# A change to a kernel

A Trainium2 kernel in raw Bass. Each change is traced through the code before it is run; then its result is given, and at the end why.

## The inputs

From the reference program:

~~~python
D_MODEL = 1024
BATCH = 1
SEQ = 512
DEPTH = 2
DEC_BATCH = 8
DEC_SEQ = 8
PAST_LEN = 2048
PAGE_SIZE = 128
D_MIX = D_MODEL
HEAD_DIM = 64
D_ATTN = D_MIX // 2
N_HEADS_A = D_ATTN // HEAD_DIM
ROPE_THETA = 500000.0
IDX_HEADS = 8
IDX_DIM = 64
TOPK_MAX = 256
Q_BLOCK = 128
D_POOL = D_MIX // 4
POOL_WINDOWS = (2, 4, 8, 16)
N_POOL_GROUPS = len(POOL_WINDOWS)
POOL_GROUP_DIM = D_POOL // N_POOL_GROUPS
POOL_STATE = max(POOL_WINDOWS) - 1
D_SGU = D_MIX - D_ATTN - D_POOL
SGU_HEADS = 4
SGU_HEAD_DIM = D_SGU // SGU_HEADS
CHUNK = 128
EPS = 1e-6
NEG_INF = -1e30
IN_SPLIT = (D_ATTN, D_ATTN, D_ATTN, IDX_HEADS * IDX_DIM, IDX_DIM, IDX_HEADS, D_ATTN,
            D_POOL, D_POOL, D_SGU, D_SGU, D_SGU)
IN_OFFSETS = tuple(int(o) for o in np.cumsum(IN_SPLIT)[:-1])
D_IN = int(sum(IN_SPLIT))
kernel_name = 'hybrid_dsa_pool_sgu_decode_step'
_drawn_inputs = setup_inputs
def setup_inputs(seed: int = 0) -> dict:
    key = jax.random.key(seed)
    ks = jax.random.split(key, 16)
    f32 = jnp.float32
    n_pages = PAST_LEN // PAGE_SIZE
    n_used = DEC_BATCH * n_pages
    n_pool = (n_used * 5) // 4
    page_table = jax.random.permutation(ks[0], n_pool)[:n_used].reshape(DEC_BATCH, n_pages).astype(jnp.int32)
    nrm = lambda k, s: jax.random.normal(k, s, f32)
    x_prompt = nrm(ks[1], (BATCH, SEQ, D_MODEL))
    x_sample = nrm(ks[2], (DEC_BATCH, DEC_SEQ, D_MODEL))
    cache_k = nrm(ks[3], (DEPTH, n_pool, PAGE_SIZE, N_HEADS_A, HEAD_DIM))
    cache_v = nrm(ks[4], (DEPTH, n_pool, PAGE_SIZE, N_HEADS_A, HEAD_DIM))
    cache_kidx = nrm(ks[5], (DEPTH, n_pool, PAGE_SIZE, IDX_DIM))
    state_pool = nrm(ks[6], (DEPTH, DEC_BATCH, POOL_STATE, D_POOL))
    norm_pre = 1.0 + 0.05 * nrm(ks[7], (DEPTH, D_MODEL))
    w_in = nrm(ks[8], (DEPTH, D_MODEL, D_IN)) * D_MODEL ** -0.5
    pool_w = nrm(ks[9], (DEPTH, N_POOL_GROUPS, POOL_GROUP_DIM, POOL_GROUP_DIM)) * POOL_GROUP_DIM ** -0.5
    pool_scale = 1.0 + 0.1 * nrm(ks[10], (DEPTH, D_POOL))
    sgu_w = nrm(ks[11], (DEPTH, SGU_HEADS, CHUNK, CHUNK)) * CHUNK ** -0.5
    sgu_b = 1.0 + 0.05 * nrm(ks[12], (DEPTH, SGU_HEADS, CHUNK))
    sgu_norm = 1.0 + 0.05 * nrm(ks[13], (DEPTH, D_SGU))
    w_out = nrm(ks[14], (DEPTH, D_MIX, D_MODEL)) * D_MIX ** -0.5
    norm_post = 1.0 + 0.05 * nrm(ks[15], (DEPTH, D_MODEL))
    return {'x_prompt': x_prompt, 'x_sample': x_sample, 'cache_k': cache_k, 'cache_v': cache_v,
            'cache_kidx': cache_kidx, 'state_pool': state_pool, 'page_table': page_table,
            'norm_pre': norm_pre, 'w_in': w_in, 'pool_w': pool_w, 'pool_scale': pool_scale,
            'sgu_w': sgu_w, 'sgu_b': sgu_b, 'sgu_norm': sgu_norm, 'w_out': w_out, 'norm_post': norm_post}
def setup_inputs(seed=0):
    import zlib
    import numpy as np
    out = dict(_drawn_inputs(seed))
    spreads = {}
    factors = {}
    for name, (base, spread) in spreads.items():
        noise = np.random.default_rng([zlib.crc32(name.encode()), seed]).standard_normal(out[name].shape)
        drawn = base * np.exp(spread * noise) if base else spread * noise
        out[name] = __import__('jax').numpy.asarray(drawn.astype(out[name].dtype))
    for name, factor in factors.items():
        out[name] = (out[name] * factor).astype(out[name].dtype)
    return out
~~~

## The kernel

This version passes the check below. Parts that the changes do not touch are left out, as marked.

~~~python
from contextlib import ExitStack
import numpy as np
import concourse.bass as bass
from concourse import mybir
F32 = mybir.dt.float32
I32 = mybir.dt.int32
ALU = mybir.AluOpType
ACT = mybir.ActivationFunctionType
AX_X = mybir.AxisListType.X
D = 1024
DEPTH = 2
SEQ = 512
NB, TQ = 8, 8
PAST = 2048
PAGE = 128
NPG = PAST // PAGE
H, HD = 8, 64
DA = H * HD
DP = 256
# ... lines 20 to 24 left out
P = 128
NS = NB * TQ
NROW = SEQ + NS
PT_TILES = SEQ // P
ST = PT_TILES
RTO = (ST, 0, 1, 2, 3)
KC = D // P
NC4 = DA // P
NKEY = PAST + NS
PAIRS = NB // 2
NCH = NPG // 4
RING = 8
# ... lines 37 to 44 stand in the diff
    return NS if rt == ST else P
def first_row(rt):
    return rt * P
CONST = {}
def _pack():
    parts = []
    def add(name, a):
        a = np.asarray(a, np.float32)
        a = a.reshape(a.shape[0], -1)
        full = np.zeros((P, a.shape[1]), np.float32)
# ... lines 55 to 61 left out
    for rt in range(PT_TILES):
# ... lines 63 to 103 left out
SELECTORS = np.stack([np.arange(NS)[:, None] == 16 * p + ((_ROW // NS) * TQ + _ROW % TQ)[None]
                      for p in range(NB // 2)], 1).reshape(NS, -1).astype(np.float32)
SELECTORS = np.tile(SELECTORS, (2, 1))
# ... lines 107 to 112 stand in the diff
        s.extend(("z", name, rt) for rt in tiles)
    def rope(name, *tiles):
        s.extend(("rope", name, rt) for rt in tiles)
    def turned(name, *tiles):
        s.extend(("T", name, rt) for rt in tiles)
    def pi(i):
        s.extend(("pi", i, h) for h in range(H))
    def step(name, p, j):
# ... lines 121 to 135 stand in the diff
    rope("ki", ST)
    z("qi", 0)
    turned("qiT", ST)
    turned("kiT", ST)
    s.append(("x", 3))
    turned("whs", ST)
    s.append(("norm", 4))
    z("qi", 1)
# ... lines 144 to 157 stand in the diff
    rope("qi", 2)
    rope("q", ST)
    rope("qi", 3)
    turned("qT", ST)
    s.append(("queries",))
    turned("qiT", 0, 1, 2, 3)
# ... lines 164 to 170 stand in the diff
    z("q", 2, 3)
    s.append(("K", 0, 2))
    z("k", ST, 0)
    s.append(("K", 0, 3))
    rope("k", ST)
    z("k", 1)
    turned("kT", ST)
# ... lines 178 to 267 stand in the diff
        return [("s",) + step[1:]]
    if kind == "turn":
        return [("pT",) + step[1:]]
    return []
def _dve_uses(step):
    kind = step[0]
# ... lines 274 to 280 stand in the diff
        return [("py", step[1])]
    if kind == "x":
        return [("x", RTO[step[1]], kh) for kh in range(2)]
    if kind == "sT":
        return [("gaTs",), ("yTs",)]
# ... lines 286 to 292 stand in the diff
)
ACT_NO = {u: n for n, u in enumerate(ACT_USES)}
DVE_NO = {u: n for n, u in enumerate(DVE_USES)}
NA, ND = len(ACT_USES), len(DVE_USES)
ACT_FULL = {u: sum(v[0] != "s" for v in ACT_USES[:n + 1]) for n, u in enumerate(ACT_USES)}
# ... lines 298 to 311 left out
        elif t[0] in ("K", "V") and t[2] < NCH:
# ... lines 313 to 321 left out
def build(nc, x_prompt, x_sample, k_pages_t, v_pages_n, kidx_t, state_pool, page_order, norm_pre_t, w_in, pool_w,
# ... lines 323 to 326 left out
    with ExitStack() as ctx:
# ... lines 328 to 337 left out
        X = r1[:, :].rearrange("p (t d) -> p t d", t=5)
        SCW = {1: (0, 256), 2: (256, 384), 3: (640, 512)}
        SCP = r1[:, 0:1152]
        NSC = NCH * 256 + NS
        SC = r1[:, 1152:1152 + NSC]
        MSK = r1[:, 1152:1152 + NSC // 2].bitcast(mybir.dt.bfloat16)
# ... lines 344 to 347 left out
        HT = ht[:, :].rearrange("p (k n) -> p k n", k=KC)
        wr = sb("wr", 2 * KC * 512)
        W = [wr[:, i * KC * 512:(i + 1) * KC * 512].rearrange("p (k n) -> p k n", k=KC) for i in range(2)]
        vt = sb("vt", 5 * DA)
        V = vt[:, :].rearrange("p (t d) -> p t d", t=5)
# ... lines 353 to 358 left out
        QBX = r2[:, :].rearrange("p (c x) -> p c x", c=NC4)
# ... lines 360 to 364 left out
        ZA = za[:, :].rearrange("p (t d) -> p t d", t=5)
        ZB = zb[:, :].rearrange("p (t d) -> p t d", t=5)
        OD = ZA[:, ST, DP:2 * DP]
# ... lines 368 to 371 left out
        KW = [KWP[k // 3][0][:, k % 3, :] for k in range(KC)]
# ... lines 373 to 379 left out
        RS = [rs[:, i * 512:(i + 1) * 512] for i in range(2)]
        QI2 = rs[0:NS, 0:1024]
        gr = sb("gr", 5120)
        OB = [gr[:, 2560 + 512 * i:2560 + 512 * (i + 1)] for i in range(2)]
        GA = gr[:, 0:2560].rearrange("p (t d) -> p t d", t=5)
# ... lines 385 to 392 left out
        WHS = small[:, 1024:1280].rearrange("p (p2 n) -> p p2 n", p2=4)
        KINT = small[:, 1280:1344]
        cst = sb("cst", consts.shape[1])
        def const(name, parts=P):
# ... lines 397 to 400 left out
        REP = repb[:, :].rearrange("p (a n) -> p a n", a=PAIRS)
        COS = const("cos").rearrange("p (t d) -> p t d", t=5)
        SIN = const("sin").rearrange("p (t d) -> p t d", t=5)
        BAND = const("band").rearrange("p (g n) -> p g n", g=4)
        BAND0 = const("band0").rearrange("p (g n) -> p g n", g=4)
        PREV = const("prev").rearrange("p (g n) -> p g n", g=4)
        PSTATE = const("pstate", NB * NSTATE).rearrange("p (g n) -> p g n", g=4)
        PNEW = const("pnew", NS).rearrange("p (g n) -> p g n", g=4)
        CAUSAL, UPPER = const("causal"), const("upper")
        NEWMASK, SPREAD, BLOCK = const("newmask", NS), const("spread"), const("block", NS)
        OWN, TARGET = const("ownhead"), const("target")
# ... lines 412 to 420 left out
        PW = pw[:, :].rearrange("p (g n) -> p g n", g=2)
        stt_ = sb("stt", DP)
        plt = sb("plt", 2 * P)
        PLT = plt[:, :].rearrange("p (g n) -> p g n", g=2)
# ... lines 425 to 431 left out
        SS, VAR, RSTD = stats[:, 0:16], stats[:, 16:32], stats[:, 32:48]
# ... lines 433 to 436 left out
        MX5, MXN, ESUM = sst[:, 0:5], sst[:, 5:7], sst[:, 8:12]
# ... lines 438 to 440 left out
        CNT, NEED, REST = pick[:, 0:4], pick[:, 4:8], pick[:, 8:9]
# ... lines 442 to 446 left out
        w_in_s = [sem("w_slot0_in"), sem("w_slot1_in")]
# ... lines 448 to 450 left out
        act_full, act_free = sem("act_bank_full"), sem("act_bank_emptied")
        dve_full, dve_free = sem("dve_bank_full"), sem("dve_bank_emptied")
# ... lines 453 to 455 left out
        osq_done, ovar_ready, ostd_in = sem("out_squares_done"), sem("out_var_ready"), sem("out_sqrt_done")
# ... lines 457 to 466 left out
        smax_ready, exp_done = sem("sample_max_ready"), sem("sample_exp_done")
# ... lines 468 to 471 left out
        ga_ready = sem("scaled_gate_ready")
        y_ready = sem("branches_ready")
        x_new = sem("x_new")
        step = sem("vector_step")
        st_k, st_v, st_ki, st_xb, st_state, st_cv = (sem(n) for n in ("k_stored", "v_stored", "ki_stored", "xb_stored",
                                                                      "state_stored", "cv_stored"))
        st_x = [sem(f"x{i}_stored") for i in range(5)]
        ident_in = sem("identity_in")
        def act_no(l, *u):
            return l * NA + ACT_NO[u]
        def act_fulls(l, *u):
            return l * NF + ACT_FULL[u]
        def dve_no(l, *u):
            return l * ND + DVE_NO[u]
# ... lines 486 to 503 left out
        def _(sp):
# ... lines 505 to 514 left out
            for l in range(DEPTH):
# ... lines 516 to 526 left out
                for rt in RTO:
# ... lines 528 to 531 left out
                    sp.dma_start(X[0:rows(rt), rt, :], src).then_inc(x_in[rt], 16)
        @block.gpsimd
        def _(pool):
            n_id = CONST["ident"][1]
            pool.dma_start(cst[:, 0:n_id], consts[:, 0:n_id]).then_inc(ident_in, 16)
            def load_w(l, i):
                n = l * NW + i
# ... lines 539 to 545 stand in the diff
                    src = w_in[l, :, c0:c0 + w]
                else:
                    j, w = i - len(CHUNKS), 512
                    src = w_out[l, :, j * 512:(j + 1) * 512]
                pool.dma_start(W[n % 2][:, :, 0:w], src.rearrange("(k p) n -> p k n", p=P)).then_inc(w_in_s[n % 2], 16)
# ... lines 551 to 587 left out
            for l in range(DEPTH):
                for g in range(4, 8):
                    load_odd_keys(l, g)
                load_w(l, 2)
                store(kidx_prompt[l, 0], kidx_sample[l].rearrange("b t d -> (b t) d"), lambda rt: ZB[0:rows(rt), rt, 0:HD],
                      roped, lambda rt: l * NROPE + ROPED["ki", rt], st_ki)
# ... lines 594 to 614 stand in the diff
                if l + 1 < DEPTH:
                    pool.wait_ge(y_ready, 5 * (l + 1))
# ... lines 617 to 640 left out
        def _(act):
            def full(l, *u):
                act.wait_ge(act_full, act_fulls(l, *u))
                return act_banks[act_no(l, *u) % 2]
# ... lines 645 to 697 left out
            for l in range(DEPTH):
                for s in ORDER:
# ... lines 700 to 745 left out
                    elif s[0] == "exp":
                        i = s[1] % 2
                        act.wait_ge(smax_ready, l * PAIRS + s[1] + 1)
                        nc.scalar.activation(SHC[i], SHC[i], ACT.Exp, bias=MXN[:, i:i + 1], scale=HD ** -0.5,
                                             accum_out=ESUM[:, 2 * i:2 * i + 1])
                        nc.scalar.activation(SHN[i], SHN[i], ACT.Exp, bias=MXN[:, i:i + 1], scale=HD ** -0.5,
                                             accum_out=ESUM[:, 2 * i + 1:2 * i + 2]).then_inc(exp_done, 1)
                    elif s[0] == "turn":
# ... lines 754 to 757 left out
                        nc.scalar.activation(r[0:m, 0:w], b[0:m, 0:w], ACT.Copy).then_inc(act_free, 1)
                    elif s[0] == "ln root":
                        act.wait_ge(ln_var, l + 1)
                        for rt in RTO:
                            m = rows(rt)
                            ins = nc.scalar.activation(RSTD[0:m, 5 + rt:6 + rt], VAR[0:m, 5 + rt:6 + rt], ACT.Sqrt)
                        ins.then_inc(ln_root, 1)
                    elif s[0] == "gaT":
                        i = s[1]
# ... lines 767 to 791 stand in the diff
                    if i >= 2:
                        act.wait_ge(x_new, l * 5 + i - 1)
                    o = OB[i % 2][0:m, :]
                    if rt == ST:
                        nc.scalar.activation(o[:, 0:256], b[0:NS, 0:256], ACT.Copy)
                        nc.scalar.activation(o[:, 256:512], b[NS:2 * NS, 0:256], ACT.Copy).then_inc(act_free, 1)
                    else:
                        nc.scalar.activation(o, b[0:m, :], ACT.Copy).then_inc(act_free, 1)
                    act.wait_ge(act_free, act_no(l, "o", rt, 1) + 1)
                    nc.scalar.activation(RS[1][0:m, :], o, ACT.Square, accum_out=SS[0:m, 15:16]).then_inc(osq_done, 1)
# ... lines 802 to 806 left out
        def _(dve):
            steps = [0]
            def then(ins):
                steps[0] += 1
                ins.then_inc(step, 1)
                dve.wait_ge(step, steps[0])
            def full(l, *u):
                n = dve_no(l, *u)
                dve.wait_ge(dve_full, n + 1)
                return dve_banks[n % 2]
# ... lines 817 to 820 left out
            def rope(view, m, heads, rt):
                rp = RP[ropes[0] % 2]
                if ropes[0] >= 2:
                    dve.wait_ge(roped, ropes[0] - 1)
                ropes[0] += 1
                z = view.rearrange("p (h d) -> p h d", h=heads)
                c = COS[0:m, rt:rt + 1, :].to_broadcast([m, heads, 16])
                r = rp[0:m, 0:heads * 16].rearrange("p (h d) -> p h d", h=heads)
                lo = SIN[0:m, rt:rt + 1, 0:8].to_broadcast([m, heads, 8])
                hi = SIN[0:m, rt:rt + 1, 8:16].to_broadcast([m, heads, 8])
                nc.vector.tensor_tensor(r[:, :, 0:8], z[:, :, 8:16], lo, ALU.mult)
                then(nc.vector.tensor_tensor(r[:, :, 8:16], z[:, :, 0:8], hi, ALU.mult))
                then(nc.vector.tensor_tensor(z[:, :, 0:16], z[:, :, 0:16], c, ALU.mult))
                return nc.vector.tensor_tensor(z[:, :, 0:16], z[:, :, 0:16], r, ALU.add)
# ... lines 835 to 887 left out
            def take(m, part, i, k, eq, rank, out):
# ... lines 889 to 893 left out
                for c0 in range(0, part.shape[1], w):
                    e = eq[:, c0:min(c0 + w, part.shape[1])]
                    r = rank[:, 0:e.shape[1]]
                    then(nc.vector.tensor_tensor_scan(r, e, e, 0.0, ALU.add, ALU.max))
                    then(nc.vector.scalar_tensor_tensor(e, r, NEED[0:m, 0:1], e, ALU.is_le, ALU.mult))
# ... lines 899 to 910 stand in the diff
                    else:
# ... lines 912 to 921 stand in the diff
                e = ESUM[:, 2 * i:2 * i + 1]
                then(nc.vector.tensor_tensor(e, e, ESUM[:, 2 * i + 1:2 * i + 2], ALU.add))
                then(nc.vector.reciprocal(e, e))
                dve.wait_ge(out_full, l * PAIRS + p + 1)
# ... lines 926 to 929 left out
            def sample_out(l, p):
                b = full(l, "yo", p)
                nc.vector.tensor_copy(YOS[:, :, p * 16:(p + 1) * 16].rearrange("p (e c) n -> p c e n", e=2),
                                      b[:, 0:64].rearrange("p (c e n) -> p c e n", c=2, e=2)).then_inc(dve_free, 1)
# ... lines 934 to 996 left out
            def prompt_logits(l, n):
# ... lines 998 to 1000 left out
                mask = CAUSAL if i == 0 else SCP[:, SCW[i][0]:SCW[i][0] + w]
                nc.vector.tensor_tensor_reduce(SP_[n % 4][:, 0:w], b[:, 0:w], mask, 1.0, -3e38, ALU.add, ALU.max,
                                               MXP[:, n:n + 1]).then_inc(dve_free, 1)
                dve.wait_ge(dve_free, dve_no(l, "qk", n) + 1)
                nc.vector.tensor_scalar(NB_[:, n:n + 1], MXP[:, n:n + 1], -HD ** -0.5, None, ALU.mult).then_inc(nb_ready, 1)
            def scale_gate(l, i):
# ... lines 1007 to 1012 stand in the diff
            def gate_heads(l, i):
                b = full(l, "gaT", i)
                dve.wait_ge(pvp_free, l * PT_TILES + i + 1)
                nc.vector.tensor_tensor(GA[:, i, :], GA[:, i, :], b[:, :], ALU.mult).then_inc(dve_free, 1)
            def norm_gating(l, rt):
# ... lines 1018 to 1021 left out
                nc.vector.tensor_tensor(vc, vc, gsgu[0:m, :], ALU.mult).then_inc(vn_ready, 1)
# ... lines 1023 to 1055 left out
            parts = [SCP[:, c0:c0 + w] for c0, w in (SCW[i] for i in (1, 2, 3))]
            for l in range(DEPTH):
                for s in ORDER:
# ... lines 1059 to 1095 left out
                    elif s[0] == "pi":
# ... lines 1097 to 1100 left out
                        dve.wait_ge(act_free, act_no(l, "pi", i, h) + 1)
                        wcol = WI[:, i, h:h + 1]
                        if h == 0:
                            nc.vector.tensor_scalar(SCP[:, c0:c0 + w], r[:, 0:w], wcol, None, ALU.mult).then_inc(rs_dve, 1)
                        else:
                            dve.wait_ge(rs_dve, l * len(PI) + n)
                            nc.vector.scalar_tensor_tensor(SCP[:, c0:c0 + w], r[:, 0:w], wcol, SCP[:, c0:c0 + w],
                                                           ALU.mult, ALU.add).then_inc(rs_dve, 1)
                        if h == H - 1:
                            dve.wait_ge(rs_dve, l * len(PI) + n + 1)
# ... lines 1111 to 1117 stand in the diff
                        search_bits(s[1], s[2], parts)
                    elif s[0] == "ptake":
                        i = s[1]
                        w = parts[i].shape[1]
# ... lines 1122 to 1195 left out
        def _(pe):
            def act_bank(l, *u):
                n = act_no(l, *u)
                if n >= 2:
                    pe.wait_ge(act_free, n - 1)
                return act_banks[n % 2]
# ... lines 1202 to 1206 left out
            def sample_product(b, weights, w):
                for k in range(KC):
                    for t in range(2):
                        mm = pe.matmul(b[t * NS:(t + 1) * NS, 0:w // 2], HT[:, k, SEQ:SEQ + NS],
                                       weights[:, k, t * (w // 2):(t + 1) * (w // 2)],
                                       start=(k == 0), stop=(k == KC - 1), skip_group_check=True)
                return mm
# ... lines 1214 to 1243 left out
            def turned(l, name, rt):
                if name == "qiT" and rt == ST:
                    b = dve_bank(l, "qiT", rt)
                    pe.wait_ge(qi2_ready, l + 1)
                    for h in range(H):
                        t = pe.transpose(b[:, h * NS:(h + 1) * NS], QI2[:, h * P:(h + 1) * P], IDENT[0:NS, 0:NS])
                    t.then_inc(dve_full, 1)
                elif name == "kiT":
                    b = dve_bank(l, "kiT", rt)
                    if rt == ST:
                        pe.wait_ge(kid_ready, l * 5 + 1)
                        t = pe.transpose(b[:, 0:NS], ZB[0:NS, ST, 128:256], IDENT[0:NS, 0:NS])
                    else:
                        pe.wait_ge(kid_ready, (l + 1) * 5)
                        for i in range(PT_TILES):
                            t = pe.transpose(b[:, i * P:(i + 1) * P], ZB[:, i, 128:256], IDENT)
                    t.then_inc(dve_full, 1)
                elif name == "whs":
                    b = dve_bank(l, "whs", rt)
                    pe.wait_ge(wexp_ready, l + 1)
                    for p in range(4):
                        t = pe.transpose(b[:, p * NS:(p + 1) * NS], WEXP[:, p * P:(p + 1) * P], IDENT[0:NS, 0:NS])
                    t.then_inc(dve_full, 1)
                elif name == "sgus":
                    b = dve_bank(l, "sgus", rt)
                    pe.wait_ge(wt_ready, l + 1)
                    pe.wait_ge(const_in, 48)
                    pe.matmul(b[0:NS, 0:32], SPREAD, WT[:, :, 0:TQ], start=True, stop=True)
                    pe.matmul(b[0:NS, 32:36], SPREAD, sbt[:, 0:4], start=True, stop=True).then_inc(dve_full, 1)
                else:
                    kind = {"qiT": "qi", "qT": "q", "kT": "k"}[name]
                    transpose_tile(l, name, ZB if name == "kT" else ZA, rt, l * NROPE + ROPED[kind, rt])
# ... lines 1276 to 1293 left out
            def sum_heads(l, n):
# ... lines 1295 to 1303 left out
                for t in range(halves):
                    mm = pe.matmul(hs_banks[j % 2][t * NS:(t + 1) * NS, 0:w // halves], WHS[:, p, :],
# ... lines 1306 to 1310 left out
            def k_step(l, s):
# ... lines 1312 to 1315 left out
                for u in range(2):
# ... lines 1317 to 1320 left out
                    for k in range(2):
                        for par in range(2):
                            for e in range(2):
                                r0, q0 = par * NS + e * HW, (2 * p + par) * NS + e * HW
                                mm = pe.matmul(bk[r0:r0 + HW, u * 256:(u + 1) * 256], QBX[:, 2 * e + k, q0:q0 + HW],
                                               two[par][:, :, 2 * e + k, :], start=(k == 0), stop=(k == 1),
                                               tile_position=(0, r0), skip_group_check=True)
                            if k == 1:
                                mm.then_inc(group_used, 1)
            def new_keys(l, p):
                if p == 0:
                    pe.wait_ge(dve_free, dve_no(l, "kT", ST) + 1)
                bk = act_bank(l, "snew", p)
                for par in range(2):
                    for k in range(2):
                        for e in range(2):
                            r0, q0 = par * NS + e * HW, (2 * p + par) * NS + e * HW
                            mm = pe.matmul(bk[r0:r0 + HW, 0:NS], QBX[:, 2 * e + k, q0:q0 + HW],
# ... lines 1339 to 1347 stand in the diff
                        for e in range(2):
                            j = n // 2 * 2 + e
                            mm = pe.matmul(bk[:, e * 256:(e + 1) * 256], REP[h, p, :], MSK[h, j * 256:(j + 1) * 256],
                                           start=True, stop=True)
                    else:
                        mm = pe.matmul(bk[:, 0:NS], REP[0:NS, p, :], MSK[0:NS, NCH * 256:NSC], start=True, stop=True)
                    mm.then_inc(dve_full, 1)
            def turn_weights(l, p, j):
                if j == 0:
                    pe.wait_ge(exp_done, l * PAIRS + p + 1)
# ... lines 1358 to 1365 left out
            def v_step(l, s):
# ... lines 1367 to 1372 left out
                if j < NCH:
                    for u in range(2):
                        s0 = [group(l, GROUP[s] + 2 * u + par) for par in range(2)]
                        for e in range(2):
                            for par in range(2):
                                for g in range(2):
                                    r0 = par * NS + g * HW
                                    c0 = (u * 2 + e) * P + r0
                                    mm = pe.matmul(acc[r0:r0 + HW, 0:DP], r[:, c0:c0 + HW],
# ... lines 1382 to 1386 left out
                else:
                    if p == 0:
                        pe.wait_ge(act_free, act_no(l, "z", "v", ST) + 1)
                    for par in range(2):
                        for g in range(2):
                            r0 = par * NS + g * HW
                            mm = pe.matmul(acc[r0:r0 + HW, 0:DP], r[0:NS, r0:r0 + HW],
# ... lines 1394 to 1402 left out
            def pool_and_gate(l, rt):
                m = rows(rt)
                b = dve_bank(l, "pl", rt)
                for g in range(4):
# ... lines 1407 to 1416 left out
                    else:
                        pe.matmul(b[part, c0:c0 + P], xb, BAND[:, g, :], start=True, stop=False, skip_group_check=True)
                        mm = pe.matmul(b[part, c0:c0 + 16], ZA[:, rt - 1, g * HD:(g + 1) * HD], PREV[:, g, :],
# ... lines 1420 to 1422 left out
                for h in range(4):
                    lhs = WS[:, h, :] if rt == ST else WT[:, h, :]
                    mm = pe.matmul(b[0:m, h * HD:(h + 1) * HD], lhs, ZB[0:m, rt, DP + h * HD:DP + (h + 1) * HD],
                                   start=True, stop=True)
                mm.then_inc(dve_full, 1)
            def pool_product(l, rt):
# ... lines 1429 to 1431 left out
                for g in range(2):
                    mm = pe.matmul(b[0:m, g * P:(g + 1) * P], PLT[:, g, 0:m], PW[:, g, :], start=True, stop=True)
# ... lines 1434 to 1441 left out
            def prompt_values(l, m):
# ... lines 1443 to 1447 left out
                for kb in range(i + 1):
                    for e in range(2):
                        mm = pe.matmul(pvp_banks[i % 2][e * HD:(e + 1) * HD, c0:c0 + P], V[:, kb, (h + e) * HD:(h + e + 1) * HD],
                                       PTS[(2 * m + e) % 4][:, kb * P:(kb + 1) * P], start=(kb == 0), stop=(kb == i),
                                       tile_position=(0, e * HD), skip_group_check=True)
                mm.then_inc(pvp_done, 1)
            def turn_x(l, i):
                rt = RTO[i]
                m = rows(rt)
                pe.wait_ge(xn_ready, l * 5 + i + 1)
                for kh in range(2):
                    b = dve_bank(l, "x", rt, kh)
                    for k in range(4):
# ... lines 1461 to 1466 stand in the diff
                turn_x(0, i)
            for l in range(DEPTH):
                for s in ORDER:
# ... lines 1470 to 1479 left out
                    elif s[0] == "pi":
                        i, h = s[1:]
                        w = (i + 1) * P
                        if PI[s] == 0:
                            pe.wait_ge(dve_free, max(dve_no(l, "kiT", 0), dve_no(l, "qiT", 3)) + 1)
                        b = act_bank(l, "pi", i, h)
                        part = slice((h % 2) * HD, (h % 2 + 1) * HD)
                        pe.matmul(b[:, 0:w], QIT[part, h // 2, i * P:(i + 1) * P], kip[part, 0:w],
                                  start=True, stop=True).then_inc(act_full, 1)
                    elif s[0] == "K":
                        k_step(l, s)
# ... lines 1491 to 1497 stand in the diff
                        v_step(l, s)
                    elif s[0] == "yo":
                        turn_out(l, s[1])
                    elif s[0] == "pool":
                        pe.wait_ge(vn_ready, l * 5 + RTO.index(s[1]) + 1)
# ... lines 1503 to 1507 left out
                    elif s[0] == "pt":
                        n = s[1]
                        b = dve_bank(l, "pt", n)
                        pe.wait_ge(p_ready, l * len(HEADS) + n + 1)
                        for kb in range(HEADS[n][0] + 1):
                            t = pe.transpose(b[:, kb * P:(kb + 1) * P], SP_[n % 4][:, kb * P:(kb + 1) * P], IDENT)
# ... lines 1514 to 1519 stand in the diff
                        pe.wait_ge(ga_ready, l * PT_TILES + i + 1)
                        for c in range(NC4):
                            t = pe.transpose(b[:, c * P:(c + 1) * P], GA[:, i, c * P:(c + 1) * P], IDENT)
                        t.then_inc(dve_full, 1)
                    elif s[0] == "yT":
                        i = s[1]
                        b = dve_bank(l, "yT", i)
                        pe.wait_ge(dve_free, dve_no(l, "py", i) + 1)
# ... lines 1528 to 1530 left out
                    elif s[0] == "sT":
# ... lines 1532 to 1535 left out
                        b = dve_bank(l, "yTs")
                        pe.wait_ge(dve_free, dve_no(l, "py", ST) + 1)
                        for c in range(4):
# ... lines 1539 to 1563 stand in the diff
         (DEPTH, 1, NSTATE, DP), (DEPTH, NB, TQ, H, HD), (DEPTH, NB, TQ, H, HD), (DEPTH, NB, TQ, HD),
         (DEPTH, NB, NSTATE, DP), (DEPTH, NB, TQ, DP)]
# ... lines 1566 to 1586 left out
        args.append(nc.dram_tensor(name, a.shape, _mybir.dt.from_np(a.dtype), kind="ExternalInput").ap())
# ... lines 1588 to 1593 left out
~~~

## The check

Each version is built for the chip and then run in the instruction-level simulator with its race detector on. The run must end, and the outputs must be finite and agree with the reference within bounds. A version can fail by a data race, a semaphore race, a deadlock, NaN or inf, wrong values, a read of memory that it has not written, or a refusal by the build. The simulator fills memory that was never written with NaN and refuses most reads of bytes that still belong to an earlier tile. The race detector takes semaphore waits and drains, with what follows from them, as order. Queue order serves between TensorE's matmuls and transposes, except in the row-tile case below; on another engine it does not order a compute instruction's write after an earlier compute instruction's read, whatever the distance. It also counts as data races, when nothing orders them, two engines on one PSUM bank and 32-partition quadrant, reads included; two matmuls from different row tiles of one tiling mode into one bank and quadrant; and two Pool instructions in which different Q7 cores both read or both write the same 16 partitions, the cores being counted from each operand's start partition. A wait on an engine's compute instruction covers its earlier compute instructions. Most reads of SBUF or PSUM bytes last written under another tensor's name are refused, padding included.

## Change 1, to the kernel above

~~~diff
--- before.py
+++ after.py
@@ -37,8 +37,8 @@
 BITS = 31
 HW = NS // 2
 KI0, KIW = 2048, 72
-CHUNKS = (("qi", 1536, 512), ("q", 0, 512), ("k", 512, 512), ("ga", 2120, 512),
-          ("gc", 3656, 256), ("v", 1024, 512), ("xg", 2632, 512), ("uv", 3144, 512))
+CHUNKS = (("qi", 1536, 512), ("q", 0, 512), ("k", 512, 512), ("v", 1024, 512),
+          ("xg", 2632, 512), ("gc", 3656, 256), ("uv", 3144, 512), ("ga", 2120, 512))
 CHUNK = {name: (i, c0, n) for i, (name, c0, n) in enumerate(CHUNKS)}
 NW = len(CHUNKS) + 2
 def rows(rt):
@@ -107,6 +107,7 @@
 BIT_TABLE = np.tile(np.append(1 << np.arange(BITS - 1, -1, -1), 0).astype(np.int32)[None], (P, 1))
 HEADS = [(i, h) for i in range(PT_TILES) for h in range(H)]
 SI = [(j, p) for j in range(NCH + 1) for p in range(PAIRS)]
+MASK_PARTS = ((0, 1), (2, 3), (4,))
 def _order():
     s = []
     def z(name, *tiles):
@@ -121,15 +122,17 @@
         if name == "V":
             s.append(("turn", p, j))
         s.append((name, p, j))
-    def pis(i, h0):
-        s.extend(("pi", i, h) for h in range(h0, h0 + 4))
+    def pi(i):
+        s.extend(("pi", i, h) for h in range(H))
+    def masks(p, *parts):
+        s.extend(("mask", p, n) for n in parts)
     def heads(m):
         if m < len(HEADS) // 2:
             s.extend(("qk", n) for n in (2 * m, 2 * m + 1))
             s.extend(("hexp", n) for n in (2 * m, 2 * m + 1))
-    def values(m):
-        s.extend(("pt", n) for n in (2 * m, 2 * m + 1))
-        s.append(("pv", m))
+    def weights(m):
+        if m >= 0:
+            s.extend(("pt", n) for n in (2 * m, 2 * m + 1))
     z("qi", ST)
     z("ki", ST)
     rope("qi", ST)
@@ -144,14 +147,15 @@
     s.append(("x", 4))
     rope("qi", 0, 1)
     for n in range(len(SI) + 1):
+        if n == 2 * PAIRS:
+            z("qi", 2)
         if n < len(SI):
             s.append(("si", n))
         if n > 0:
             s.append(("hs", n - 1))
             if n % PAIRS == 0:
                 s.append(("sc", n // PAIRS - 1))
-    s.append(("sel", 0, 9))
-    z("qi", 2)
+    s.append(("sel", 0, 7))
     z("q", ST)
     z("qi", 3)
     z("ki", 0, 1, 2, 3)
@@ -164,7 +168,7 @@
     rope("ki", 0, 1, 2, 3)
     z("q", 0)
     turned("kiT", 0)
-    s.append(("sel", 9, 29))
+    s.append(("sel", 7, 29))
     s.append(("K", 0, 0))
     z("q", 1)
     s.append(("K", 0, 1))
@@ -178,90 +182,93 @@
     s += [("sel", 29, BITS), ("take",)]
     s.append(("K", 1, 0))
     z("k", 2, 3)
-    s += [("snew", 0), ("mask", 0), ("exp", 0)]
-    z("ga", ST)
-    pis(1, 0)
+    s.append(("snew", 0))
+    masks(0, 0)
+    z("v", ST)
+    masks(0, 1)
     s.append(("K", 1, 1))
-    z("ga", 0)
-    pis(1, 4)
+    masks(0, 2)
+    s.append(("exp", 0))
+    pi(1)
+    z("v", 0)
+    pi(2)
+    s.append(("K", 1, 2))
+    z("v", 1)
+    pi(3)
     s.append(("turn", 0, 0))
-    z("ga", 1)
-    s.append(("V", 0, 0))
-    pis(2, 0)
-    s.append(("turn", 0, 1))
-    z("ga", 2)
-    s.append(("V", 0, 1))
-    pis(2, 4)
-    z("ga", 3)
-    s.append(("K", 1, 2))
-    pis(3, 0)
-    s.append(("turn", 0, 2))
-    z("gc", ST)
-    s.append(("V", 0, 2))
-    pis(3, 4)
-    s.append(("turn", 0, 3))
-    s.append(("psel", 0, 2))
-    z("gc", 0, 1)
-    s.append(("V", 0, 3))
-    z("gc", 2)
-    s += [("K", 1, 3), ("snew", 1), ("mask", 1), ("exp", 1), ("turn", 0, 4), ("psel", 2, 5)]
-    rope("k", 0, 1, 2, 3)
-    z("gc", 3)
-    turned("sgus", ST)
-    z("v", ST)
-    s += [("V", 0, 4), ("turn", 1, 0)]
-    turned("kT", 0, 1)
-    z("v", 0)
-    s += [("K", 2, 0), ("psel", 5, 10)]
-    turned("kT", 2, 3)
-    z("v", 1)
-    s += [("V", 1, 0), ("turn", 1, 1), ("od", 0)]
     rope("q", 0, 1, 2, 3)
-    s.append(("psel", 10, 18))
     z("v", 2)
+    s += [("V", 0, 0), ("turn", 0, 1)]
     turned("qT", 0, 1)
-    s += [("K", 2, 1), ("yo", 0)]
+    rope("k", 0, 1)
     z("v", 3)
     turned("qT", 2, 3)
-    s += [("V", 1, 1), ("turn", 1, 2)]
-    s.append(("psel", 18, 24))
-    z("xg", ST, 0)
+    s.append(("K", 1, 3))
+    s.append(("psel", 0, 3))
+    z("xg", ST)
+    s.append(("snew", 1))
+    masks(1, 0)
+    s += [("V", 0, 1), ("turn", 0, 2)]
+    masks(1, 1)
+    z("xg", 0)
+    masks(1, 2)
+    s.append(("exp", 1))
+    rope("k", 2, 3)
+    turned("sgus", ST)
+    turned("kT", 0, 1)
+    s.append(("psel", 3, 8))
+    s += [("V", 0, 2), ("turn", 0, 3)]
+    z("xg", 1)
+    turned("kT", 2, 3)
+    s.append(("psel", 8, 16))
+    s.append(("K", 2, 0))
+    z("xg", 2)
+    s += [("V", 0, 3), ("turn", 0, 4)]
+    z("xg", 3)
+    s += [("V", 0, 4), ("turn", 1, 0), ("K", 2, 1), ("od", 0), ("psel", 16, 26)]
+    z("gc", ST, 0)
+    s += [("yo", 0), ("psel", 26, BITS)]
+    z("gc", 1)
     s.append(("K", 2, 2))
-    s.append(("psel", 24, BITS))
     filler = {
-        0: [("z", "xg", 1), ("V", 1, 2), ("turn", 1, 3), ("ptake", 0)],
-        1: [("z", "xg", 2), ("K", 2, 3), ("ptake", 1)],
-        2: [("z", "xg", 3), ("V", 1, 3), ("turn", 1, 4), ("ptake", 2)],
-        3: [("z", "uv", ST), ("snew", 2), ("mask", 2), ("exp", 2), ("V", 1, 4), ("od", 1)],
-        4: [("z", "uv", 0), ("K", 3, 0), ("yo", 1), ("turn", 2, 0)],
-        5: [("z", "uv", 1), ("V", 2, 0), ("turn", 2, 1)],
-        6: [("z", "uv", 2), ("K", 3, 1), ("V", 2, 1), ("turn", 2, 2)],
-        7: [("z", "uv", 3), ("K", 3, 2)],
-        8: [("V", 2, 2), ("turn", 2, 3)] + [("ln", rt) for rt in RTO] + [("ln root",)],
-        9: [("K", 3, 3), ("ln scale", ST), ("ln scale", 0), ("pool", ST), ("snew", 3), ("mask", 3), ("exp", 3), ("pool w", ST)],
-        10: [("V", 2, 3), ("turn", 2, 4), ("ln scale", 1), ("pool", 0), ("turn", 3, 0), ("pool w", 0)],
-        11: [("V", 2, 4), ("od", 2), ("ln scale", 2), ("pool", 1), ("V", 3, 0), ("turn", 3, 1), ("pool w", 1)],
-        12: [("ln scale", 3), ("pool", 2), ("yo", 2), ("yT", 0), ("pool w", 2), ("V", 3, 1), ("turn", 3, 2)],
-        13: [("pool", 3), ("yT", 1), ("pool w", 3), ("V", 3, 2), ("turn", 3, 3)],
-        14: [("yT", 2), ("turn", 3, 4), ("V", 3, 3)],
-        15: [("V", 3, 4), ("yT", 3), ("od", 3)],
+        0: [("z", "gc", 2), ("V", 1, 0), ("turn", 1, 1), ("ptake", 0), ("z", "gc", 3)],
+        1: [("z", "uv", ST), ("K", 2, 3), ("ptake", 1)],
+        2: [("z", "uv", 0), ("V", 1, 1), ("turn", 1, 2), ("snew", 2), ("ptake", 2)],
+        3: [("mask", 2, 0), ("z", "uv", 1), ("mask", 2, 1), ("V", 1, 2), ("turn", 1, 3), ("mask", 2, 2), ("exp", 2)],
+        4: [("z", "ga", 0), ("V", 1, 3), ("turn", 1, 4)],
+        5: [("V", 1, 4), ("K", 3, 0), ("z", "uv", 2), ("turn", 2, 0), ("od", 1)],
+        6: [("z", "uv", 3), ("V", 2, 0), ("turn", 2, 1), ("yo", 1)],
+        7: [("ln", rt) for rt in RTO] + [("ln root",), ("K", 3, 1), ("z", "ga", 1)],
+        8: [("V", 2, 1), ("turn", 2, 2), ("ln scale", ST), ("ln scale", 0), ("pool", ST), ("pool w", ST)],
+        9: [("K", 3, 2), ("ln scale", 1), ("pool", 0), ("pool w", 0)],
+        10: [("V", 2, 2), ("turn", 2, 3), ("z", "ga", 2), ("ln scale", 2), ("ln scale", 3)],
+        11: [("K", 3, 3), ("pool", 1), ("snew", 3), ("pool w", 1)],
+        12: [("mask", 3, 0), ("V", 2, 3), ("turn", 2, 4), ("mask", 3, 1), ("z", "ga", ST), ("mask", 3, 2), ("exp", 3)],
+        13: [("V", 2, 4), ("pool", 2), ("turn", 3, 0), ("pool w", 2), ("od", 2)],
+        14: [("z", "ga", 3), ("V", 3, 0), ("turn", 3, 1), ("pool", 3), ("pool w", 3)],
+        15: [("yT", 0), ("yT", 1), ("V", 3, 1), ("turn", 3, 2), ("yo", 2)],
+        16: [("yT", 2), ("yT", 3), ("o", 0)],
     }
     for m in range(len(HEADS) // 2 + 1):
         heads(m)
+        weights(m - 1)
         if m > 1 and m % 4 == 1:
             s.append(("gate", m // 4 - 1))
-        s += filler.get(m, [])
-        if m > 0:
-            values(m - 1)
+        s += filler[m]
         if m > 1 and m % 4 == 1:
             s.append(("gaT", m // 4 - 1))
-    s += [("gate", 3), ("yo", 3), ("sT",), ("gaT", 3)]
+        if m > 0:
+            s.append(("pv", m - 1))
+    s += [("V", 3, 2), ("turn", 3, 3), ("gate", 3), ("o", 1), ("gaT", 3), ("o", 2), ("V", 3, 3), ("turn", 3, 4), ("o", 3),
+          ("V", 3, 4), ("od", 3), ("yo", 3), ("sT",), ("o", ST)]
     return s
 ORDER = _order()
 def _act_uses(step):
     kind = step[0]
     if kind in ("z", "pi", "snew"):
         return [step]
+    if kind == "o":
+        return [step + (0,)]
     if kind == "si":
         return [("si",) + SI[step[1]]]
     if kind == "K":
@@ -274,7 +281,7 @@
     if kind == "T":
         return [step[1:]]
     if kind == "mask":
-        return [("mk", step[1], n) for n in range(NCH + 1)]
+        return [("mk", step[1], n) for n in MASK_PARTS[step[2]]]
     if kind == "pool":
         return [("pl", step[1]), ("sg", step[1])]
     if kind == "pool w":
@@ -286,7 +293,7 @@
     if kind in ("yo", "qk", "pt", "gaT", "yT"):
         return [step]
     return []
-ACT_USES = [u for step in ORDER for u in _act_uses(step)] + [("o", rt, j) for j in range(2) for rt in RTO]
+ACT_USES = [u for step in ORDER for u in _act_uses(step)] + [("o", rt, 1) for rt in RTO]
 DVE_USES = (
     [("x", rt, kh) for rt in RTO[:3] for kh in range(2)]
     + [u for step in ORDER for u in _dve_uses(step)]
@@ -539,7 +546,7 @@
                 if n >= 2:
                     lw, iw = divmod(n - 2, NW)
                     last = ("z", CHUNKS[iw][0], Z_STEPS[CHUNKS[iw][0]][-1]) if iw < len(CHUNKS) else \
-                        ("o", RTO[4], iw - len(CHUNKS))
+                        ("o", (ST, RTO[4])[iw - len(CHUNKS)], iw - len(CHUNKS))
                     pool.wait_ge(act_full, act_fulls(lw, *last))
                 if i < len(CHUNKS):
                     _, c0, w = CHUNKS[i]
@@ -594,21 +601,21 @@
                 load_w(l, 3)
                 load_w(l, 4)
                 load_w(l, 5)
-                load_w(l, 6)
                 store(k_prompt[l, 0].rearrange("s h d -> s (h d)"), k_sample[l].rearrange("b t h d -> (b t) (h d)"),
                       lambda rt: ZB[0:rows(rt), rt, :], roped, lambda rt: l * NROPE + ROPED["k", rt], st_k)
                 store(v_prompt[l, 0].rearrange("s h d -> s (h d)"), v_sample[l].rearrange("b t h d -> (b t) (h d)"),
                       lambda rt: V[0:rows(rt), rt, :], act_free, lambda rt: act_no(l, "z", "v", rt) + 1, st_v)
-                load_w(l, 7)
-                load_w(l, 8)
+                load_w(l, 6)
                 pool.wait_ge(act_free, z_copied(l, "xg"))
                 pool.dma_start(pool_prompt[l, 0, :, :], ZA[P - NSTATE:P, PT_TILES - 1, 0:DP]).then_inc(st_xb, 16)
                 for b in range(NB):
                     pool.dma_start(pool_sample[l, b, NSTATE - TQ:NSTATE, :],
                                    ZA[b * TQ:(b + 1) * TQ, ST, 0:DP]).then_inc(st_xb, 16)
-                load_w(l, 9)
+                load_w(l, 7)
+                load_w(l, 8)
                 pool.wait_ge(vn_ready, l * 5 + 1)
                 pool.dma_start(chunkv_sample[l].rearrange("b t d -> (b t) d"), ZB[0:NS, ST, DP:2 * DP]).then_inc(st_cv, 16)
+                load_w(l, 9)
                 pool.wait_ge(group_used, (l + 1) * NG)
                 pool.wait_ge(out_full, (l + 1) * PAIRS)
                 pool.dma_start(GPOST, norm_post[l:l + 1, :].partition_broadcast(P)).then_inc(gpost_in, 16)
@@ -767,25 +774,27 @@
                         act.wait_ge(pvp_done, l * len(HEADS) // 2 + (i + 1) * H // 2)
                         act.wait_ge(dve_full, dve_no(l, "gaT", i) + 1)
                         nc.scalar.activation(GA[:, i, :], pvp_banks[i % 2][:, :], ACT.Copy).then_inc(pvp_free, 1)
+                    elif s[0] == "o":
+                        rt = s[1]
+                        m = rows(rt)
+                        b = full(l, "o", rt, 0)
+                        if rt == 0:
+                            act.wait_ge(st_xb, 16 * 9 * (l + 1))
+                        if rt == ST:
+                            nc.scalar.activation(ZA[0:m, rt, 0:256], b[0:NS, 0:256], ACT.Copy)
+                            nc.scalar.activation(ZA[0:m, rt, 256:512], b[NS:2 * NS, 0:256], ACT.Copy).then_inc(act_free, 1)
+                        else:
+                            nc.scalar.activation(ZA[0:m, rt, :], b[0:m, :], ACT.Copy).then_inc(act_free, 1)
+                        act.wait_ge(act_free, act_no(l, "o", rt, 0) + 1)
+                        i = 10 + RTO.index(rt)
+                        nc.scalar.activation(ZB[0:m, 3, :], ZA[0:m, rt, :], ACT.Square,
+                                             accum_out=SS[0:m, i:i + 1]).then_inc(osq_done, 1)
                     elif s[0] == "hexp":
                         n = s[1]
                         w = (HEADS[n][0] + 1) * P
                         act.wait_ge(nb_ready, l * len(HEADS) + n + 1)
                         nc.scalar.activation(SP_[n % 4][:, 0:w], SP_[n % 4][:, 0:w], ACT.Exp, bias=NB_[:, n:n + 1],
                                              scale=HD ** -0.5, accum_out=SM[:, n:n + 1]).then_inc(p_ready, 1)
-                for i, rt in enumerate(RTO):
-                    m = rows(rt)
-                    b = full(l, "o", rt, 0)
-                    if i == 0:
-                        act.wait_ge(st_xb, 16 * 9 * (l + 1))
-                    if rt == ST:
-                        nc.scalar.activation(ZA[0:m, rt, 0:256], b[0:NS, 0:256], ACT.Copy)
-                        nc.scalar.activation(ZA[0:m, rt, 256:512], b[NS:2 * NS, 0:256], ACT.Copy).then_inc(act_free, 1)
-                    else:
-                        nc.scalar.activation(ZA[0:m, rt, :], b[0:m, :], ACT.Copy).then_inc(act_free, 1)
-                    act.wait_ge(act_free, act_no(l, "o", rt, 0) + 1)
-                    nc.scalar.activation(RS[0][0:m, :], ZA[0:m, rt, :], ACT.Square,
-                                         accum_out=SS[0:m, 10 + i:11 + i]).then_inc(osq_done, 1)
                 for i, rt in enumerate(RTO):
                     m = rows(rt)
                     b = full(l, "o", rt, 1)
@@ -899,12 +908,13 @@
                     if c0 + w < part.shape[1]:
                         then(nc.vector.tensor_tensor(NEED[0:m, 0:1], NEED[0:m, 0:1], rank[:, w - 1:w], ALU.subtract))
                 return nc.vector.tensor_tensor(out, part, eq, ALU.add)
-            def mask_and_max(l, p):
+            def mask_and_max(l, p, part_no):
                 i = p % 2
-                dve.wait_ge(act_free, act_no(l, "snew", p) + 1)
-                dve.wait_ge(step, steps[0])
+                if part_no == 0:
+                    dve.wait_ge(act_free, act_no(l, "snew", p) + 1)
+                    dve.wait_ge(step, steps[0])
                 keys = SHC[i].rearrange("p (a e t c) -> p a t e c", a=2, e=2, t=2)
-                for n in range(NCH + 1):
+                for n in MASK_PARTS[part_no]:
                     b = full(l, "mk", p, n)
                     if n < NCH:
                         part, add = keys[:, n // 2, n % 2, :, :], b[:, :].rearrange("p (e c) -> p e c", e=2)
@@ -912,10 +922,11 @@
                         part, add = SHN[i], b[:, 0:NS]
                     nc.vector.tensor_tensor_reduce(part, part, add, 1.0, -3e38, ALU.add, ALU.max,
                                                    MX5[:, n:n + 1]).then_inc(dve_free, 1)
-                dve.wait_ge(dve_free, dve_no(l, "mk", p, NCH) + 1)
-                then(nc.vector.tensor_reduce(MX5[:, 0:1], MX5, AX_X, ALU.max))
-                nc.vector.tensor_scalar(MXN[:, i:i + 1], MX5[:, 0:1], -HD ** -0.5, None, ALU.mult).then_inc(smax_ready, 1)
-                dve.wait_ge(smax_ready, l * PAIRS + p + 1)
+                if part_no == 2:
+                    dve.wait_ge(dve_free, dve_no(l, "mk", p, NCH) + 1)
+                    then(nc.vector.tensor_reduce(MX5[:, 0:1], MX5, AX_X, ALU.max))
+                    nc.vector.tensor_scalar(MXN[:, i:i + 1], MX5[:, 0:1], -HD ** -0.5, None, ALU.mult).then_inc(smax_ready, 1)
+                    dve.wait_ge(smax_ready, l * PAIRS + p + 1)
             def own_heads(l, p):
                 i = p % 2
                 dve.wait_ge(exp_done, l * PAIRS + p + 1)
@@ -1007,6 +1018,7 @@
                 n = i * H + H - 1
                 dve.wait_ge(p_ready, l * len(HEADS) + n + 1)
                 then(nc.vector.reciprocal(SM[:, i * H:(i + 1) * H], SM[:, i * H:(i + 1) * H]))
+                dve.wait_ge(act_free, act_no(l, "z", "ga", i) + 1)
                 ga = GA[:, i, :].rearrange("p (h d) -> p h d", h=H)
                 nc.vector.tensor_tensor(ga, ga, SM[:, i * H:(i + 1) * H].unsqueeze(2).to_broadcast([P, H, HD]), ALU.mult)\
                     .then_inc(ga_ready, 1)
@@ -1111,7 +1123,7 @@
                             d = SCP[:, c0 + w - P:c0 + w]
                             then(nc.vector.tensor_tensor(d, d, CAUSAL, ALU.add))
                     elif s[0] == "mask":
-                        mask_and_max(l, s[1])
+                        mask_and_max(l, s[1], s[2])
                     elif s[0] == "psel":
                         if s[1] == 0:
                             search_sign(parts)
@@ -1339,9 +1351,9 @@
                                            KNT[:, 2 * e + k, :], start=(k == 0), stop=(k == 1),
                                            tile_position=(0, r0), skip_group_check=True)
                 mm.then_inc(act_full, 1)
-            def spread_mask(l, p):
+            def spread_mask(l, p, part_no):
                 pe.wait_ge(madd_ready, l + 1)
-                for n in range(NCH + 1):
+                for n in MASK_PARTS[part_no]:
                     bk = dve_bank(l, "mk", p, n)
                     if n < NCH:
                         h = slice((n % 2) * NS, (n % 2 + 1) * NS)
@@ -1461,6 +1473,21 @@
                         c = (kh * 4 + k) * P
                         t = pe.transpose(b[:, k * P:k * P + m], X[0:m, rt, c:c + P], IDENT[0:m, 0:m])
                     t.then_inc(dve_full, 1)
+            def output_tile(l, rt, j):
+                n = l * NW + len(CHUNKS) + j
+                if rt == (0, ST)[j]:
+                    pe.wait_ge(w_in_s[n % 2], 16 * (n // 2 + 1))
+                m = rows(rt)
+                if j == 0:
+                    pe.wait_ge(dve_free, (dve_no(l, "yTs") if rt == ST else max(dve_no(l, "gaT", rt), dve_no(l, "yT", rt))) + 1)
+                b = act_bank(l, "o", rt, j)
+                if rt == ST:
+                    sample_product(b, W[n % 2], 512).then_inc(act_full, 1)
+                else:
+                    for k in range(KC):
+                        y = GA[:, rt, k * P:(k + 1) * P] if k < NC4 else HT[:, k, rt * P:rt * P + m]
+                        mm = pe.matmul(b[0:m, :], y, W[n % 2][:, k, :], start=(k == 0), stop=(k == KC - 1))
+                    mm.then_inc(act_full, 1)
             pe.wait_ge(ident_in, 16)
             pe.wait_ge(init_done, 1)
             for i in range(3):
@@ -1491,7 +1518,7 @@
                     elif s[0] == "snew":
                         new_keys(l, s[1])
                     elif s[0] == "mask":
-                        spread_mask(l, s[1])
+                        spread_mask(l, s[1], s[2])
                     elif s[0] == "turn":
                         turn_weights(l, s[1], s[2])
                     elif s[0] == "V":
@@ -1514,6 +1541,8 @@
                         t.then_inc(dve_full, 1)
                     elif s[0] == "pv":
                         prompt_values(l, s[1])
+                    elif s[0] == "o":
+                        output_tile(l, s[1], 0)
                     elif s[0] == "gaT":
                         i = s[1]
                         b = dve_bank(l, "gaT", i)
@@ -1539,25 +1568,10 @@
                             src = (YP if c < 2 else YS)[0:NS, ST, (c % 2) * P:(c % 2 + 1) * P]
                             t = pe.transpose(b[:, c * NS:(c + 1) * NS], src, IDENT[0:NS, 0:NS])
                         t.then_inc(dve_full, 1)
-                n0 = l * NW + len(CHUNKS)
-                for j in range(2):
-                    slot = (n0 + j) % 2
-                    pe.wait_ge(w_in_s[slot], 16 * ((n0 + j) // 2 + 1))
-                    for i, rt in enumerate(RTO):
-                        m = rows(rt)
-                        if j == 0:
-                            pe.wait_ge(dve_free, (dve_no(l, "yTs") if rt == ST else max(dve_no(l, "gaT", rt), dve_no(l, "yT", rt))) + 1)
-                        b = act_bank(l, "o", rt, j)
-                        if rt == ST:
-                            sample_product(b, W[slot], 512).then_inc(act_full, 1)
-                        else:
-                            for k in range(KC):
-                                y = GA[:, rt, k * P:(k + 1) * P] if k < NC4 else HT[:, k, rt * P:rt * P + m]
-                                mm = pe.matmul(b[0:m, :], y, W[slot][:, k, :],
-                                               start=(k == 0), stop=(k == KC - 1))
-                            mm.then_inc(act_full, 1)
-                        if j == 1 and i >= 2 and l + 1 < DEPTH:
-                            turn_x(l + 1, i - 2)
+                for i, rt in enumerate(RTO):
+                    output_tile(l, rt, 1)
+                    if i >= 2 and l + 1 < DEPTH:
+                        turn_x(l + 1, i - 2)
 _INS = ["x_prompt", "x_sample", "cache_k", "cache_v", "cache_kidx", "state_pool", "page_table", "norm_pre", "w_in",
         "pool_w", "pool_scale", "sgu_w", "sgu_b", "sgu_norm", "w_out", "norm_post"]
 _OUTS = [(1, SEQ, D), (NB, TQ, D), (DEPTH, 1, SEQ, H, HD), (DEPTH, 1, SEQ, H, HD), (DEPTH, 1, SEQ, HD),
~~~

### Trace

1. Hunks in order.
- CHUNKS reordered: v, xg, gc, uv, ga are chunks 3 to 7 of ten loads, with w_out halves 8 and 9. This alters the W slots.
- MASK_PARTS; `pi(i)` takes eight heads; `weights(m)` splits pt from pv.
- ORDER rewritten: z, rope, K, V, turn, mask, psel, od, yo, ga and a new "o" step.
- `_act_uses`: ("o", rt, 0) joins ORDER; the tail keeps only ("o", rt, 1).
- load_w: the last reader of w_out half 0 is ST.
- Pool queue: loads 6 to 9 moved later.
- ACT: the first output half becomes a step; its Square scratch goes from RS[0] to ZB[:, 3, :].
- DVE: mask_and_max in three parts; scale_gate gains a wait on z ga.
- PE: spread_mask in parts; output_tile.

2. W slots. For layer 0: v n=3 slot 1, xg 4 slot 0, gc 5 slot 1, uv 6 slot 0, ga 7 slot 1, o half 0 n=8 slot 0, half 1 n=9 slot 1. Load 7 waits for the last gc (gc 3, filler 0), and the first ga is in filler 4. Load 8 waits for uv 3 (filler 6). Load 9 waits for the last ga; ORDER gives ga as 0, 1, 2, ST, 3, so that is ga 3 in filler 14, if Z_STEPS follows ORDER. Its construction is left out, but the index `[-1]` suggests a list in issue order. In layer 1, n=10 waits for `("o", ST, 0)`, the last of half 0 in ORDER, and n=11 for `("o", 3, 1)`, the last of half 1. Each overwritten slot has its true last reader.

3. Does PE wait for the right load? In `output_tile`, half 0 starts with rt 0 and half 1 with ST, matching `if rt == (0, ST)[j]`. With n=8 the value is 16*5: slot 0 received loads 0, 2, 4, 6, 8. With n=9 slot 1 has also had five. For z, ga now starts with rt 0 rather than ST. The line where z waits for W is left out; it cannot be settled here.

4. Can the Pool queue block PE? Load 3 waits for q and load 4 for k; load 5 waits for v 3, which precedes xg and gc. The k store needs rope k 3, before z xg 1, whose weights were already requested. Load 6 needs xg 3, before uv ST (filler 1). Load 7 precedes ga 0. Load 8 needs uv 3 and serves o 0 in filler 16. vn_ready comes in filler 8, load 9 in filler 14, and half 1 uses it last. Every wait points backward in ORDER, so no cycle appears.

5. HT lifetime. z ga reads HT, and yT replaces chunks 4 to 7 with branch outputs. Would a late ga read a replaced HT? ga 3 is in filler 14, ga ST in 12, and yT 0 in 15. PE issues yT after these products, matmuls complete in program order as the Trainium skill's TensorE page states, and the DVE copy follows the bank-full count. That order is sufficient.

6. GA. `scale_gate` multiplies GA[:, i]. gate 0 at m=5 needs ga 0 (filler 4); hexp 7 belongs to heads(3), so p_ready alone would not cover it. The added `dve.wait_ge(act_free, act_no(l, "z", "ga", i) + 1)` does. gate 1 at m=9 has ga 1 from filler 7; gate 2 at 13 has ga 2 from 10; gate 3 has ga 3 from 14. ga ST is before sT, and o tiles in between make PE wait for act_free counts past it.

7. gaT and pv. gaT 0 at m=5 now precedes pv 4, and ACT needs pvp_done of 4, from pv 0 to 3 at m=1 to 4. gaT 3 comes after pv 15. pv 8, returning to pvp bank 0, is at m=9, after gaT 0; its wait is left out, but the order is compatible.

8. Masks. Parts (0,1), (2,3), (4,) give five banks, in the same order on PE and DVE. `if part_no == 0` waits for snew; act_free then covers the earlier K copies on ACT, and parts 1 and 2 need no newer ACT data. Part 2 waits for bank 4 freed, then reduces MX5. The next pair starts after smax_ready. exp always follows part 2.

9. Sample buffers. K 2 0 refills SHC[0] before turn 0 4. Does turn 0 4 still read it? It concerns the new keys, SHN; turn 0 3 is earlier on PE, and the ACT copy waits for K's bank. snew 2 (filler 2) is after turn 0 4. K 3 0 (filler 5) is after turn 1 3 and 1 4. Turn and V alternate with each turn first, through turn 3 4 then V 3 4. exp 2 (filler 3) precedes turn 2 0 (5); exp 3 (12) precedes turn 3 0 (13). od 0 precedes V 1 0, od 1 V 2 0, od 2 V 3 0, and each yo precedes the next od. ESUM column 0 is read by od 0 before mask 2, whose smax_ready admits exp 2.

10. Prompt. psel ranges 0-3-8-16-26-31 are contiguous. ptake 0, 1, 2 in fillers 0 to 2 precede heads(4), the first with i=1. kT 2, 3 now follow qT. Would an unseen qk wait naming only qT miss kT 3? DVE uses run kT 3, yo 0, qk 0; a two-bank rotation makes qk 0 wait until kT 3 is freed.

11. ZA in step o. rt 0 overwrites xg: pool 1 reads ZA 0 through PREV in filler 11, and pool 3 is in 14, before o 0 in 16. The DRAM stores are held by `act.wait_ge(st_xb, 16 * 9 * (l + 1))` at rt 0, now the first: one plus eight DMAs. ZA ST holds OD, last read by yo 3, before o ST on PE.

12. Scratch ZB[:, 3, :]. It held uv for tile 3. PE reads it in pool 3; DVE ends with py 3, which `pe.wait_ge(dve_free, dve_no(l, "py", i) + 1)` covers at yT 3, immediately ahead of o 0. ACT waits for o 0 to be full, hence after all of those. Successive Squares are separated by `act.wait_ge(act_free, ...)` on a later ACT copy, which covers the earlier Square. The k store read ZB before uv replaced it.

13. SS columns: `10 + RTO.index(rt)` keeps the tile mapping. osq_done still gets five increments before half 1, in another tile order. The DVE waits are left out; a wait on the half-1 count covers all five.

14. pool, pool w. PLT is single: ST in 8, 0 in 9, 1 in 11, 2 in 13, 3 in 14, each pool w ahead of the next pool. ln comes after uv 3, and vn_ready keeps RTO order.

15. v, xg and gc moved before or between pi and psel. V tiles are now written while pi still runs; whether V, QIT or the search scratch share bytes is in left-out lines. xg writes ZA only after qT 2, 3 have been transposed.

16. Weighing: no printed line shows a fault. The riskiest new access is the Square into ZB tile 3, closed by yT 3's py wait and o 0's bank-full wait. The remaining doubts are z's weight wait with ga 0 first, and aliases of V. A pass is forecast; failing that, a data race is likeliest.

Verdict before the run: it passes the check (chance of passing: 70 in 100).

### Result

The version passed the check. It also gave the right result on a Trainium2 chip.

## Why change 1 passed

A near version failed with a data race:

~~~text
RaceCondition: Single-core race (core 0)
READ(gr) without proper synchronization with prior op WRITE(gr) which is Activation instruction #149, but this READ is only synchronized with Activation instructions through #148.
Prior Instruction I-7323 : ACT Activation wait:S[act_bank_full]>=95 out=[dt.float32@gr_set:[[5120, 128], [1, 512]]] in=[dt.float32@bank0_set:[[512, 128], [1, 512]], 0, 1, 0] func=ActivationFunctionType.Silu  update:S[act_bank_emptied]++1
[cut]
~~~

From that version to this one:

~~~diff
--- before.py
+++ after.py
@@ -1019,4 +1019,5 @@
                 dve.wait_ge(p_ready, l * len(HEADS) + n + 1)
                 then(nc.vector.reciprocal(SM[:, i * H:(i + 1) * H], SM[:, i * H:(i + 1) * H]))
+                dve.wait_ge(act_free, act_no(l, "z", "ga", i) + 1)
                 ga = GA[:, i, :].rearrange("p (h d) -> p h d", h=H)
                 nc.vector.tensor_tensor(ga, ga, SM[:, i * H:(i + 1) * H].unsqueeze(2).to_broadcast([P, H, HD]), ALU.mult)\
~~~

The weakest place is the multiply in `scale_gate`, which reads and rewrites `GA[:, i, :]`. In the kernel before the change, every z ga step preceded all hexp steps on ACT. The check's rule that a wait on an engine's compute instruction covers its earlier compute instructions therefore made the `p_ready` wait cover the gate tile.

The new order breaks that. Gate 0 waits for hexp 7, issued in heads(3), but ga 0 is written in filler 4. Gate 1's `p_ready` wait names hexp 15, in heads(7), and ga 1 follows in filler 7; but DVE takes the banks of pt 16 and 17 (weights(8)) before gate 1, and PE's pt 17 waits for hexp 17 in heads(8), after ga 1, so by the printed order gate 1 is still covered. Gates 2 and 3 remain covered: hexp 23 (heads(11)) follows ga 2 in filler 10, and hexp 31 (heads(15)) follows ga 3 in filler 14.

`dve.wait_ge(act_free, act_no(l, "z", "ga", i) + 1)` restores the order. The near version differs only in lacking it. Its message names the write, I-7323, a Silu of 512 columns into `gr` that increments `act_bank_emptied`, and a read synchronized only through Activation #148 instead of #149. Counting the uses in ORDER, 95 full banks is the count that ga 0 of layer 0 waits for, so the write is gate tile 0. The reader is cut; the one added line, directly ahead of the multiply, points to the gate 0 multiply.

The trace in hindsight. Step 6 decided it: hexp 7 belongs to heads(3), ga 0 to filler 4, so `p_ready` "alone would not cover it", and it quotes the added wait. It did not say that only gate 0 depends on the line: gate 1 is covered through pt 17, and gates 2 and 3 by `p_ready`. Step 16 ranked the Square into ZB tile 3 as riskiest; the near run points to GA. One detail of step 15 is false: gc moved later, not before or between pi and psel, and gc 1 to 3 now follow the last psel. Steps 2, 3, 10 and 15 leaned on left-out lines (Z_STEPS, z's weight wait, the qk wait and `dve_bank`, aliases of V). The pass settles those doubts for this version in the checker, and the chip's right result was reported separately.

To carry over. When a producer step moves later in a queue, check for each tile whether the consumer's old wait names an instruction issued after the producer's new place; here that failed for tiles 0 and 1, and only tile 0 had no other wait to cover it.
